# A change to a kernel

A Trainium2 kernel in Tile for eight cores. Each change is traced through the code before it is run; then its result is given, and at the end why.

## The inputs

From the reference program:

~~~python
D_MODEL = 1024
BATCH = 1
SEQ = 1024
DEPTH = 2
HEAD_DIM = 64
A_HEADS = 6
A_NOPE = 64
A_ROPE = 32
A_V = 64
Q_LORA = 768
KV_LORA = 256
ROPE_THETA = 10000.0
B_HEADS = 6
DILATED_PATTERNS = ((128, 1), (512, 4), (2048, 16))
C_HEADS = 4
IDX_HEADS = 8
IDX_DIM = 64
TOPK_MAX = 256
Q_BLOCK = 128
A_WIDTH = A_HEADS * A_V
B_WIDTH = B_HEADS * HEAD_DIM
C_WIDTH = C_HEADS * HEAD_DIM
MIX_WIDTH = A_WIDTH + B_WIDTH + C_WIDTH
N_ALIBI = B_HEADS + C_HEADS
SPLIT_SIZES = (Q_LORA, KV_LORA, A_ROPE,
               B_WIDTH, B_WIDTH, B_WIDTH,
               C_WIDTH, C_WIDTH, C_WIDTH,
               IDX_HEADS * IDX_DIM, IDX_DIM, IDX_HEADS,
               MIX_WIDTH)
IN_WIDTH = sum(SPLIT_SIZES)
SPLIT_POINTS = [int(v) for v in np.cumsum(SPLIT_SIZES)[:-1]]
ALPHA = (2 * DEPTH) ** 0.25
BETA = (8 * DEPTH) ** -0.25
kernel_name = "hybrid_mla_dilated_dsa_deepnorm"
F32 = jnp.float32
_drawn_inputs = setup_float32
def setup_float32(seed: int = 0) -> dict:
    key = jax.random.key(0)
    ks = jax.random.split(key, 14)
    nrm = jax.random.normal
    return {
        "x": nrm(ks[0], (BATCH, SEQ, D_MODEL), F32),
        "c": nrm(ks[1], (BATCH, D_MODEL), F32),
        "w_ada": nrm(ks[2], (DEPTH, D_MODEL, 3 * D_MODEL), F32) * (0.1 * D_MODEL ** -0.5),
        "b_ada": nrm(ks[3], (DEPTH, 3 * D_MODEL), F32) * 0.02,
        "w_in": nrm(ks[4], (DEPTH, D_MODEL, IN_WIDTH), F32) * D_MODEL ** -0.5,
        "q_norm_g": 1.0 + 0.02 * nrm(ks[5], (DEPTH, Q_LORA), F32),
        "kv_norm_g": 1.0 + 0.02 * nrm(ks[6], (DEPTH, KV_LORA), F32),
        "w_uq": nrm(ks[7], (DEPTH, Q_LORA, A_HEADS * (A_NOPE + A_ROPE)), F32) * Q_LORA ** -0.5,
        "w_uk": nrm(ks[8], (DEPTH, KV_LORA, A_HEADS * A_NOPE), F32) * KV_LORA ** -0.5,
        "w_uv": nrm(ks[9], (DEPTH, KV_LORA, A_HEADS * A_V), F32) * KV_LORA ** -0.5,
        "w_out": nrm(ks[10], (DEPTH, MIX_WIDTH, D_MODEL), F32) * (BETA * MIX_WIDTH ** -0.5),
        "ln_g": 1.0 + 0.02 * nrm(ks[11], (DEPTH, D_MODEL), F32),
        "ln_b": 0.02 * nrm(ks[12], (DEPTH, D_MODEL), F32),
    }
def setup_float32(seed=0):
    import zlib
    import numpy as np
    out = dict(_drawn_inputs(seed))
    spreads = {}
    factors = {'b_ada': 6.647, 'q_norm_g': 8.0, 'kv_norm_g': 8.0, 'w_uq': 2.985, 'w_uk': 3.328}
    for name, (base, spread) in spreads.items():
        noise = np.random.default_rng([zlib.crc32(name.encode()), seed]).standard_normal(out[name].shape)
        drawn = base * np.exp(spread * noise) if base else spread * noise
        out[name] = __import__('jax').numpy.asarray(drawn.astype(out[name].dtype))
    for name, factor in factors.items():
        out[name] = (out[name] * factor).astype(out[name].dtype)
    return out
def setup_inputs():
    return {k: jnp.asarray(v).astype(jnp.bfloat16) for k, v in setup_float32(0).items()}
~~~

## The kernel

This version passes the check below. Parts that the changes do not touch are left out, as marked.

~~~python
import math
from contextlib import ExitStack
from concourse.libnrt import PhysicalAddress, get_dma_mask_from_physical, logical_to_physical_core_id
import numpy as np
import ml_dtypes
import concourse.bass as bass
from concourse import mybir
F32 = mybir.dt.float32
F16 = mybir.dt.float16
BF16 = mybir.dt.bfloat16
OP = mybir.AluOpType
ACTF = mybir.ActivationFunctionType
AX = mybir.AxisListType
ALPHA = 4.0 ** 0.25
ASC = 96.0 ** -0.5
SLOPES = [2.0 ** (-8.0 * i / 10) for i in range(1, 11)]
GROUPS = [list(range(8))]
NBIS = 6
def input_shard_spec():
    r8 = ("core_a", "core_b", "hbm")
    return {
        "x": (None, r8, None),
        "w_ada": (None, None, r8),
        "b_ada": (None, r8),
    }
def _tables():
    S = 1024
# ... lines 28 to 33 left out
    cm = np.where(dist >= 0, 0.0, -1e30).astype(ml_dtypes.bfloat16).reshape(8, 128, S)
    def btab(d, slope, neg):
        mult = ((d >= 0) & (d <= 128)) * 1.0 + ((d >= 0) & (d <= 512) & (d % 4 == 0)) + ((d >= 0) & (d % 16 == 0))
        return np.where(mult > 0, np.log(np.maximum(mult, 1)) - slope * d, neg)
# ... lines 38 to 58 left out
def kernel(tc, ins, outs):
# ... lines 60 to 70 left out
    with ExitStack() as st:
        cpool = st.enter_context(tc.sbuf_pool(name="const", bufs=1))
# ... lines 73 to 75 left out
        ap1 = st.enter_context(tc.sbuf_pool(name="act1", bufs=1))
        ap2 = st.enter_context(tc.sbuf_pool(name="act2", bufs=2))
# ... lines 78 to 82 left out
        mm = nc.tensor.matmul
        def S_tile():
            return psS.tile([128, 1024], F32, name="S", tag="S")
        def v3(t):
            return t[:].rearrange("p (a b) -> p a b", b=128)
        def T_tile(dt=F16, w=1024):
            return psT.tile([128, w], dt, name="T", tag="T")
        def M_tile():
            return psM.tile([128, 512], F32, name="M", tag="M")
        pe_only = [None]
        def pe_manual(on, also=()):
            if on:
                pe_only[0] = tc.manual_schedule(engines={mybir.EngineType.PE, *also})
                pe_only[0].__enter__()
            else:
                pe_only[0].__exit__(None, None, None)
        wz = cpool.tile([128, 128], BF16, name="wz")
        nc.vector.memset(wz[:], 0.0)
        def warm(n):
            w = M_tile()
            for _ in range(n):
                mm(v3(w), wz[:], wz[:].unsqueeze(1).to_broadcast([128, 4, 128]), start=True, stop=True)
        def core_slice(t):
            return t[bass.ds(pid, 1), :, :].rearrange("o p n -> (o p) n")
        vecb = cpool.tile([48, 128], BF16, name="vecb")
        nc.vector.memset(vecb[:], 0.0)
        idf = cpool.tile([128, 128], F32, name="idf")
        wada = [w1.tile([128, 8, 384], BF16, name="wada0", tag="wo")]
# ... lines 111 to 119 left out
        xb = ap1.tile([128, 1024], BF16, name="xb", tag="th")
        nc.sync.dma_start(out=xb[:], in_=ins["x"][0, :, :])
        CH = {
# ... lines 123 to 126 left out
        ORDER = ["x1", "x0", "ckv", "cq0", "cq1", "kb", "vb", "qb", "kc", "vc", "qc", "g0", "g1", "g2"]
        def after(tile_, src):
            if src is None:
                nc.gpsimd.memset(tile_, 0.0)
            else:
                nc.scalar.copy(tile_, src)
        def load_w(l, d=None, names=ORDER, gates={}):
            d = {} if d is None else d
            for n in names:
                c0, n_ = CH[n]
                w = wpool.tile([128, 8, 384], BF16, name="wc", tag="wc")
# ... lines 138 to 141 left out
                if n == "x0" and l == 0:
                    cs_ = cpool.tile([128, 32], F32, name="cs")
                    nc.sync.dma_start(out=cs_[:], in_=core_slice(t_cs))
                    d["cs"] = cs_
                if n == "ckv":
                    up = d["up"] = w1.tile([128, 10, 576], BF16, name="wup", tag="wup")
# ... lines 148 to 152 left out
                if n == "cq1":
# ... lines 154 to 156 left out
                    nc.sync.dma_start(out=up[:, 0:6, :], in_=ins["w_uq"][l].rearrange("(k p) n -> p k n", p=128))
            return d
        def load_w_late(l, d, gate):
            wo = w1.tile([128, 8, 1024], BF16, name="wo", tag="wo")
            after(wo[0:1, 0, 0:1], gate)
            nc.sync.dma_start(out=wo[:], in_=ins["w_out"][l].rearrange("(k p) n -> p k n", p=128))
            lng = w1.tile([128, 1024], BF16, name="lng", tag="lng")
            lnb = w1.tile([128, 1024], BF16, name="lnb", tag="lnb")
            after(lnb[0:1, 0:1], None)
            nc.sync.dma_start(out=lng[:], in_=ins["ln_g"][l:l + 1, :].to_broadcast([128, 1024]))
            nc.sync.dma_start(out=lnb[:], in_=ins["ln_b"][l:l + 1, :].to_broadcast([128, 1024]))
            d.update(wo=wo, lng=lng, lnb=lnb)
        idb = cpool.tile([128, 128], BF16, name="idb")
        nc.vector.tensor_copy(idb[:], idf[:])
        idh = cpool.tile([128, 128], F16, name="idh")
        nc.vector.tensor_copy(idh[:], idf[:])
        ones = cpool.tile([128, 128], F32, name="ones")
        nc.vector.memset(ones[:], 1.0)
        mhalf = cpool.tile([128, 1], F32, name="mhalf")
        nc.vector.memset(mhalf[:], -0.5)
        dsl = cpool.tile([128, 4, 128], F16, name="dsl")
        for h in range(4):
            nc.gpsimd.tensor_scalar(dsl[:, h, :], idf[:], SLOPES[6 + h], 0.0, OP.mult, OP.add)
        iot = cpool.tile([128, 8], F32, name="iot")
        for j in range(8):
            nc.gpsimd.memset(iot[:, j:j + 1], float(j))
        pe_manual(True)
        warm(7)
        vt = psT.tile([128, 48], BF16, name="vt", tag="T")
        nc.tensor.transpose(vt[:], vecb[:], idb[0:48, 0:48])
        vec = cpool.tile([128, 48], F32, name="vec")
        nc.vector.tensor_copy(vec[:], vt[:])
        sc_t = cpool.tile([128, 8], F32, name="sc_t")
# ... lines 190 to 192 left out
        sc2 = cpool.tile([128, 8, 2], F16, name="sc2")
        nc.vector.tensor_copy(sc2[:, :, 0], sc_t[:])
        nc.vector.tensor_sub(sc2[:, :, 1], sc_t[:], sc2[:, :, 0])
        def open_exchange(l):
            gi, gcv, K1, Q1, KQ, V = [gp.tile(sh_, F16, name=n_, tag=n_) for n_, sh_ in (
                ("gi", [128, 8, 128]), ("gcv", [128, 8, 512]), ("K1", [128, 8, 2, 128]), ("Q1", [128, 8, 2, 128]), ("KQ", [64, 8, 2, 128]), ("V", [128, 8, 128]))]
            ma = cpool.tile([128, 8, 3], F32, name="mod_all%d" % l)
            cm = tc.collective(replica_groups=GROUPS, shared_outs=[gi[:], gcv[:], K1[:], Q1[:], KQ[:], V[:], ma[:]], sems=7)
            return cm, cm.__enter__(), ma, (gi, gcv, K1, Q1, KQ, V)
        def calc_mod(l, cc, ma):
            pm = psM.tile([128, 3, 2], F32, name="pm", tag="M")
            for j in range(3):
                for k in range(8):
                    mm(pm[:, j, :], wada[l][:, k, j * 128:(j + 1) * 128], sc2[:, k, :], start=(k == 0), stop=(k == 7))
            me = cpool.tile([128, 3], F32, name="mod_me%d" % l)
            mt = cpool.tile([128, 3], F32, name="mod_t%d" % l)
            nc.vector.tensor_add(mt[:], pm[:, :, 0], vec[:, 8 + 3 * l:11 + 3 * l])
            nc.vector.tensor_add(me[:], mt[:], pm[:, :, 1])
            cc.remote_dma_broadcast_einops(ma[:], me[:], remote_sem=cc.sems[6], repeat="R p f -> S p R f")
            cc.wait_inc(cc.sems[6], 16, acquire=[ma[:]])
            m = cpool.tile([128, 24], F32, name="modc%d" % l)
            nc.vector.tensor_copy(m[:], ma[:].rearrange("p r j -> p (r j)"))
            nc.vector.tensor_scalar(m[:, 8:24], m[:, 8:24], 1.0, None, OP.add)
            if l == 1:
                t = cpool.tile([128, 8], F32, name="lnmod")
                nc.vector.tensor_mul(t[:], vec[:, 38:46], m[:, 8:16])
                nc.vector.tensor_add(m[:, 0:8], m[:, 0:8], t[:])
                nc.vector.tensor_mul(m[:, 8:16], m[:, 8:16], vec[:, 30:38])
            return m, me
        exch = [open_exchange(0), None]
        mod0, me0 = calc_mod(0, exch[0][1], exch[0][2])
        modc = [mod0, None]
        ax = ap1.tile([128, 1024], F32, name="ax", tag="ax")
        nc.gpsimd.tensor_scalar(ax[:], xb[:], ALPHA, 0.0, OP.mult, OP.add)
        xsrc = xb
        W = load_w(0, None, ORDER[:4], {"x0": me0[0:1, 0:1], "up": me0[0:1, 1:2], "ckv": me0[0:1, 2:3], "cq0": me0[0:1, 1:2]})
        cmA = cpool.tile([128, 1024], BF16, name="cmA")
        def load_tables(gate):
            after(cmA[0:1, 0:1], gate)
            nc.sync.dma_start(out=cmA[:], in_=core_slice(t_cm))
            after(tb1[0:1, 0:1], gate)
            nc.sync.dma_start(out=tb1[:], in_=core_slice(t_t1))
            nc.sync.dma_start(out=tb2[:], in_=core_slice(t_t2))
            nc.sync.dma_start(out=nd[:], in_=core_slice(t_nd))
            nc.sync.dma_start(out=fl[:], in_=core_slice(t_fl))
        fl = cpool.tile([128, 17 + 6 * NBIS], F32, name="fl")
        tb1 = cpool.tile([128, 1024], F32, name="tb1")
        tb2 = cpool.tile([128, 2560], F16, name="tb2")
        nd = cpool.tile([128, 1024], F16, name="nd")
        def rstd_of(ss, n, eps, tag, eng=nc.vector):
            r = sm.tile([128, 1], F32, name="r" + tag, tag="r" + tag)
            eng.tensor_scalar(r[:], ss, 1.0 / n, eps, OP.mult, OP.add)
            r2 = sm.tile([128, 1], F32, name="q" + tag, tag="q" + tag)
            nc.gpsimd.tensor_tensor(r2[:], r[:], mhalf[:], OP.pow)
            return r2
        mK1 = gp.tile([128, 8, 2, 128], F16, name="mK1", tag="mK1")
        mQ1 = gp.tile([128, 8, 2, 128], F16, name="mQ1", tag="mQ1")
        krp = ap1.tile([128, 1, 96], F16, name="krp", tag="krp")
        qrp = ap1.tile([128, 6, 96], F16, name="qrp", tag="qrp")
        qiz = cpool.tile([128, 8, 128], F16, name="qiz")
        qcz = cpool.tile([128, 4, 128], F16, name="qcz")
# ... lines 254 to 260 left out
        for l in range(2):
            full_lo = l == 0
            mc = modc[l]
            hf = ap2.tile([128, 8, 128], F32, name="hf", tag="Sm")
            hh = ap1.tile([128, 8, 128], F16, name="hh", tag="hh")
            hl = ap1.tile([128, 8, 128], BF16, name="hl", tag="hl")
            xtb = [psT.tile([128, 4, 128], BF16 if l == 0 else F32, name="xt", tag="T") for _ in range(2)]
            for k in range(8):
                nc.tensor.transpose(xtb[k // 4][:, k % 4, :], xsrc[:, k * 128:(k + 1) * 128], idb[:] if l == 0 else idf[:])
            if l == 0:
                warm(8)
            def hmod(dst, k):
                if k < 4:
                    nc.vector.tensor_scalar(dst[:, k, :], xtb[k // 4][:, k % 4, :], mc[:, 8 + k:9 + k], mc[:, k:k + 1], OP.mult, OP.add)
                else:
                    nc.scalar.activation(dst[:, k, :], xtb[k // 4][:, k % 4, :], ACTF.Identity, scale=mc[:, 8 + k:9 + k], bias=mc[:, k:k + 1])
            for k in range(8):
                hmod(hh, k)
            def low_part():
                for k in range(8):
                    hmod(hf, k)
                for k in range(2):
                    ks = slice(k * 4, k * 4 + 4)
                    (nc.vector if k == 0 else nc.gpsimd).tensor_tensor(hl[:, ks, :], hf[:, ks, :], hh[:, ks, :], OP.subtract)
            if l == 0:
                low_part()
            def gt_(shape, name, dt=F16):
                return gp.tile(shape, dt, name=name, tag=name)
# ... lines 289 to 291 left out
            mV = gt_([128, 8, 128], "mV")
            cc_cm, cc, _, (gi, gcv, K1, Q1, KQ, V) = exch[l]
            def row_proj(o, w, c0, n, lo=False):
                steps = [(hh, k) for k in range(8)] + ([(hl, k) for k in range(8)] if lo else [])
                for i, (h, k) in enumerate(steps):
                    mm(o, h[:, k, :], w[:, k, c0:c0 + n], start=(i == 0), stop=(i == len(steps) - 1))
            def col_proj(o, wf, lo=False, gap=0):
                steps = [(hh, k) for k in range(8)] + ([(hl, k) for k in range(8)] if lo else [])
                for i, (h, k) in enumerate(steps):
                    if i == 8 and gap:
                        warm(gap)
                    mm(o, wf(k), h[:, k, :], start=(i == 0), stop=(i == len(steps) - 1))
            def rope(dst, src, nh, eng=nc.vector):
                t1 = ap1.tile([128, 6, 32], F32, name="rp1", tag="rp1")
                t2 = ap1.tile([128, 6, 32], F32, name="rp2", tag="rp2")
                cs = cst
                cb = cs[:, 0:16].unsqueeze(1).to_broadcast([128, nh, 16])
                sb = cs[:, 16:32].unsqueeze(1).to_broadcast([128, nh, 16])
                eng.tensor_tensor(t1[:, 0:nh, 0:16], src[:, :, 0:16], cb, OP.mult)
                eng.tensor_tensor(t1[:, 0:nh, 16:32], src[:, :, 0:16], sb, OP.mult)
                eng.tensor_tensor(t2[:, 0:nh, 0:16], src[:, :, 16:32], sb, OP.mult)
                eng.tensor_tensor(t2[:, 0:nh, 16:32], src[:, :, 16:32], cb, OP.mult)
                eng.tensor_tensor(dst[:, 0:nh, 64:80], t1[:, 0:nh, 0:16], t2[:, 0:nh, 0:16], OP.subtract)
                eng.tensor_tensor(dst[:, 0:nh, 80:96], t1[:, 0:nh, 16:32], t2[:, 0:nh, 16:32], OP.add)
            up = W["up"]
            sh = ap1.tile([128, 3, 128], F16, name="sh", tag="sh")
            sl = ap1.tile([128, 3, 128], F16, name="sl", tag="sl")
            def stg(ps_, scale, eng=nc.vector):
                nc.scalar.mul(sh[:], ps_[:, 0:3, :], scale)
                if eng is nc.gpsimd:
                    sf = ap1.tile([128, 3, 128], F32, name="sf", tag="th")
                    nc.scalar.mul(sf[:], ps_[:, 0:3, :], scale)
                    nc.gpsimd.tensor_tensor(sl[:], sf[:], sh[:], OP.subtract)
                    return
                nc.vector.scalar_tensor_tensor(sl[:], ps_[:, 0:3, :], scale, sh[:], OP.mult, OP.subtract)
            cst = cst if l else W["cs"]
            pe_manual(False)
            ms = tc.manual_schedule(engines={mybir.EngineType.Pool, mybir.EngineType.PE, mybir.EngineType.DVE})
            ms.__enter__()
            def send_all(i, g, m):
                cc.remote_dma_broadcast_einops(g[:], m[:], remote_sem=cc.sems[i], repeat="R p f -> S p R f")
                cc.wait_inc(cc.sems[i], 16, acquire=[g[:]])
            def send_a2a(i, g, m):
                if len(g.shape) == 4:
                    ga, ma = g[:].rearrange("p r a b -> p r (a b)"), m[:].rearrange("p r a b -> p r (a b)")
                else:
                    ga, ma = g[:], m[:]
                cc.remote_dma_broadcast_einops(ga, ma, remote_sem=cc.sems[i], rearrange="R p S f -> S p R f")
                cc.wait_inc(cc.sems[i], 16, acquire=[g[:]])
            w = W["x1"]
            pk = M_tile()
            col_proj(pk[0:64, 0:128], lambda k: w[:, k, 256:320], lo=full_lo, gap=6)
            nc.scalar.copy(mi[0:64, :], pk[0:64, 0:128])
            nc.vector.tensor_copy(mi[64:128, :], pk[0:64, 0:128])
            send_all(0, gi, mi)
            if l == 0:
                load_w(0, W, ORDER[4:7], {"cq1": None, "kb": None, "vb": None})
                load_tables(None)
                load_w(0, W, ORDER[7:12])
            pw = M_tile()
            row_proj(pw[:, 0:8], w, 320, 8, lo=full_lo)
            wi = sm.tile([128, 8], F32, name="wi", tag="wi")
            nc.vector.tensor_copy(wi[:], pw[:, 0:8])
            if l == 1:
                low_part()
            pk = M_tile()
            for t in range(4):
                ww = W["x0"] if t < 2 else W["x1"]
                col_proj(v3(pk)[:, t, :], lambda k: ww[:, k, (t % 2) * 128:(t % 2) * 128 + 128], lo=full_lo)
            nc.scalar.copy(qiz[0:64, 0:8:2, :], v3(pk)[0:64, :, :])
            nc.scalar.copy(qiz[64:128, 1:8:2, :], v3(pk)[64:128, :, :])
            dg = ap1.tile([128, 8, 128], F16, name="dg", tag="yT")
            for h in range(8):
                nc.gpsimd.tensor_scalar(dg[:, h, :], idh[:], wi[:, h:h + 1], 1.0, OP.mult, OP.mult)
            w = W["ckv"]
            pc = M_tile()
            row_proj(pc[:, 0:288], w, 0, 288, lo=True)
            rope(krp, pc[:, 256:288].unsqueeze(1), 1)
            junk = ap2.tile([128, 1024], F16, name="junk", tag="Pt")
            ss = sm.tile([128, 1], F32, name="ss", tag="ss")
            nc.scalar.activation(junk[:, 0:256], pc[:, 0:256], ACTF.Square, accum_out=ss[:])
            rk = rstd_of(ss[:], 256, 1e-6, "k")
            ckn = ap2.tile([128, 768], F32, name="ckn", tag="Sm")
            nc.vector.tensor_scalar(ckn[:, 0:256], pc[:, 0:256], rk[:], None, OP.mult)
            score = ap1.tile([128, 1024], F32, name="score", tag="score")
            mx2 = sm.tile([128, 2], F32, name="mx2", tag="mx2")
            mn2 = sm.tile([128, 2], F32, name="mn2", tag="mn2")
            rls, pss = {}, {}
            def sc_l(n):
                half, pr = n // 4, n % 4
                L = S_tile()
                for j in range(2):
                    mm(v3(L)[:, j * 4:(j + 1) * 4, :], qiz[:, pr * 2 + j, :], gi[:, half * 4:half * 4 + 4, :], start=True, stop=True)
                rl = rls[n] = ap2.tile([128, 1024], F16, name="rl", tag="P")
                if n % 3 == 2:
                    nc.vector.tensor_scalar(rl[:], L[:], 0.0, None, OP.max)
                else:
                    nc.scalar.activation(rl[:], L[:], ACTF.Relu)
            def sc_acc(n):
                half, pr = n // 4, n % 4
                if pr == 0:
                    pss[half] = psT.tile([128, 512], F32, name="ps", tag="T")
                ps = pss[half]
                for j in range(2):
                    mm(ps[:], dg[:, pr * 2 + j, :], rls[n][:, j * 512:(j + 1) * 512], start=(pr == 0 and j == 0), stop=(pr == 3 and j == 1))
                if pr == 3:
                    hs = slice(half * 512, half * 512 + 512)
                    nc.vector.tensor_reduce(mn2[:, half:half + 1], ps[:], AX.X, OP.min)
                    nc.vector.tensor_tensor_reduce(score[:, hs], ps[:], cmA[:, hs], 1.0, -1e30, OP.add, OP.max, mx2[:, half:half + 1])
            dgf = ap2.tile([128, 8, 128], F32, name="dgf", tag="Sm")
            for t in range(8):
                nc.gpsimd.tensor_scalar(dgf[:, t, :], idf[:], mc[:, 16 + t:17 + t], 1.0, OP.mult, OP.mult)
            sc_l(0)
            sc_l(1)
            pt = T_tile()
            nc.tensor.transpose(pt[0:96, 0:128], krp[:, 0, :], idh[:])
            nc.scalar.copy(mK1[64:96, 0:6, 1, :], pt[64:96, 0:128].unsqueeze(1).to_broadcast([32, 6, 128]))
            ptf = psT.tile([128, 2, 128], F32, name="ptf", tag="T")
            for k in range(2):
                nc.tensor.transpose(ptf[:, k, :], ckn[:, k * 128:(k + 1) * 128], idf[:])
            ck_f = ap1.tile([128, 2, 128], F32, name="ck_f", tag="th")
            ck_h = ap1.tile([128, 2, 128], F16, name="ck_h", tag="ckh")
            ck_l = ap1.tile([128, 2, 128], BF16, name="ck_l", tag="ckl")
            for k in range(2):
# ... lines 416 to 421 left out
            pkn = psS.tile([128, 8, 128], F32, name="pkn", tag="S")
            for t in range(3):
                i = 0
                for c_ in (ck_h, ck_l):
                    for k in range(2):
                        mm(pkn[:, t, :], up[:, 6 + k, t * 128:(t + 1) * 128], c_[:, k, :], start=(i == 0), stop=(i == 3))
                        i += 1
            stg(pkn, 1.0)
# ... lines 430 to 434 left out
            nc.gpsimd.tensor_copy(mK1[64:128, 1:6:2, 0, :], sl[64:128, :, :])
            pv = M_tile()
            i = 0
            for c_ in (ck_h, ck_l):
                for k in range(2):
                    mm(pv[:, 0:384], c_[:, k, :], up[:, 8 + k, 0:384], start=(i == 0), stop=(i == 3))
                    i += 1
            nc.scalar.copy(mV[:, 0:6, 0:64], pv[:, 0:384].rearrange("p (a b) -> p a b", b=64))
# ... lines 443 to 446 left out
            if l == 1:
                ax = ap1.tile([128, 1024], F32, name="ax", tag="ax")
                nc.gpsimd.tensor_tensor(ax[:], xsrc[:], ln0[0][:], OP.mult)
                nc.gpsimd.tensor_tensor(ax[:], ax[:], ln0[1][:], OP.add)
                nc.gpsimd.tensor_scalar(ax[:], ax[:], ALPHA, 0.0, OP.mult, OP.add)
            upn = w1.tile([128, 6, 384], BF16, name="upn", tag="upn")
            nc.gpsimd.tensor_copy(upn[:].rearrange("p k (h b) -> p k h b", b=64), up[:, 0:6, :].rearrange("p k (h b) -> p k h b", b=96)[:, :, :, 0:64])
            gb = ap1.tile([128, 1024], F32, name="gb", tag="gb")
            def gate_row(q):
                pg = M_tile()
                for t in range(4):
                    mm(pg[:, t * 128:(t + 1) * 128], ones[:], dgf[:, q * 4 + t, :], start=True, stop=True)
                nc.scalar.mul(gb[:, q * 512:(q + 1) * 512], pg[:], 0.5)
            mx = sm.tile([128, 1], F32, name="mx", tag="mx")
            mn = sm.tile([128, 1], F32, name="mn", tag="mn")
            rng = sm.tile([128, 1], F32, name="rng", tag="rng")
            thr = sm.tile([128, 1], F32, name="thr", tag="thr")
            nc.vector.tensor_max(mx[:], mx2[:, 0:1], mx2[:, 1:2])
            nc.vector.tensor_tensor(mn[:], mn2[:, 0:1], mn2[:, 1:2], OP.min)
# ... lines 466 to 470 left out
            inv = sm.tile([128, 1], F32, name="inv", tag="inv")
            nc.vector.reciprocal(inv[:], rng[:])
            nbi = sm.tile([128, 1], F32, name="nbi", tag="nbi")
            nc.vector.scalar_tensor_tensor(nbi[:], mn[:], -1.0, inv[:], OP.mult, OP.mult)
            s16 = ap1.tile([128, 1024], F16, name="s16", tag="yT")
            nc.scalar.activation(s16[:], score[:], ACTF.Relu, scale=inv[:], bias=nbi[:])
            kK = fl[:, 11 + nq:14 + nq]
            lv = sm.tile([128, 2, 3], F32, name="lv", tag="lv")
            nc.vector.tensor_copy(lv[:, 0, :], q3[:, nq - 3:nq])
            cnt = sm.tile([128, NBIS, 3], F32, name="cnt", tag="cnt")
            tb = sm.tile([128, 3], F32, name="tb", tag="tb")
            ind = sm.tile([128, 3], F32, name="ind", tag="ind")
            nab = sm.tile([128, 1], F32, name="nab", tag="nab")
            junk8 = ap1.tile([128, 1024], BF16, name="junk8", tag="junk8")
            junk9 = ap1.tile([128, 1024], BF16, name="junk9", tag="y")
            dd = sm.tile([128, 1], F32, name="dd", tag="dd")
            def search_round(k):
                t, t_ = lv[:, k % 2, :], lv[:, (k + 1) % 2, :]
                nc.scalar.activation(junk9[:], s16[:], ACTF.Sign, bias=t[:, 0:1], accum_out=cnt[:, k, 0:1])
                for j in (1, 2):
                    nc.vector.tensor_scalar(junk8[:], s16[:], t[:, j:j + 1], None, OP.is_ge, OP.add, accum_out=cnt[:, k, j:j + 1])
                nc.vector.tensor_add(tb[:], t, q3[:, 3 * (NBIS + k):3 * (NBIS + k) + 3])
                nc.vector.scalar_tensor_tensor(ind[:], cnt[:, k, :], 1.0, kK, OP.mult, OP.is_ge, accum_out=nab[:])
                nc.vector.scalar_tensor_tensor(t_, q3[:, 3 * k:3 * k + 3], nab[:], tb[:], OP.mult, OP.add)
            def finish_search():
                wl = q3[:, 3 * NBIS - 2:3 * NBIS - 1]
                nc.vector.scalar_tensor_tensor(thr[:], wl, -0.5, lv[:, NBIS % 2, 1:2], OP.mult, OP.add)
                hi = sm.tile([128, 1], F32, name="hi", tag="hi")
# ... lines 499 to 501 left out
                cl = sm.tile([128, NBIS, 3], F32, name="cl", tag="cl")
                chi = sm.tile([128, 1], F32, name="chi", tag="chi")
# ... lines 504 to 507 left out
                sw = ap2.tile([128, 1024], F32, name="sw", tag="Sm")
# ... lines 509 to 511 left out
                m8 = sm.tile([128, 8], F32, name="m8", tag="m8")
# ... lines 513 to 515 left out
                oh = sm.tile([128, 8], F32, name="oh", tag="oh")
# ... lines 517 to 520 left out
                dl = sm.tile([128, 1], F32, name="dl", tag="dl")
                nc.vector.scalar_tensor_tensor(dl[:], dd[:], 1.0 - 2.0 ** -20, thr[:], OP.mult, OP.add)
                selm = ap1.tile([128, 1024], F16, name="selm", tag="junk8")
                nc.vector.tensor_scalar(selm[:], score[:], dl[:], 30000.0, OP.is_lt, OP.mult)
                yield selm
            cqs = ap2.tile([128, 768], F32, name="cqs", tag="Sm")
            gq = w1.tile([128, 768], BF16, name="gq", tag="lng")
            after(gq[0:1, 0:1], None)
            nc.sync.dma_start(out=gq[:], in_=ins["q_norm_g"][l:l + 1, :].to_broadcast([128, 768]))
            ss2 = sm.tile([128, 2], F32, name="ss2", tag="ss2")
            junk = ap2.tile([128, 1024], F16, name="junk", tag="Pt")
            search_round(0)
            for i in range(2):
                p_ = M_tile()
                row_proj(p_[:, 0:384], W["cq%d" % i], 0, 384, lo=True)
                nc.scalar.activation(junk[:, 0:384], p_[:, 0:384], ACTF.Square, accum_out=ss2[:, i:i + 1])
                nc.scalar.copy(cqs[:, i * 384:(i + 1) * 384], p_[:, 0:384])
# ... lines 538 to 540 left out
            ssq = sm.tile([128, 1], F32, name="ssq", tag="ssq")
# ... lines 542 to 544 left out
            def put_b(name, m1, j, scale):
                pk = M_tile()
                for t in range(3):
                    col_proj(v3(pk)[:, t, :], lambda k: W[name][:, k, t * 128:(t + 1) * 128])
                sb_ = ap2.tile([128, 3, 128], F16, name="sb_", tag="sb_")
                nc.scalar.mul(sb_[:], v3(pk)[:, 0:3, :], scale)
                nc.gpsimd.tensor_copy(m1[0:64, 6, 0, :], sb_[0:64, 0, :])
                nc.gpsimd.tensor_copy(m1[0:64, 7, 0, :], sb_[64:128, 0, :])
                mq = mKQ[:, :, j, :].rearrange("p (a b) f -> p a b f", b=2)
                for t in range(2):
                    nc.gpsimd.tensor_copy(mq[:, 2 * t, :, :], sb_[0:64, 1 + t, :].unsqueeze(1).to_broadcast([64, 2, 128]))
                    nc.gpsimd.tensor_copy(mq[:, 2 * t + 1, :, :], sb_[64:128, 1 + t, :].unsqueeze(1).to_broadcast([64, 2, 128]))
            search_round(3)
            put_b("kb", mK1, 0, 1.0)
            search_round(4)
            pv = M_tile()
            row_proj(pv[:, 0:384], W["vb"], 0, 384)
            pvv = pv[:, 0:384].rearrange("p (a b) -> p a b", b=64)
            nc.scalar.copy(mV[:, 6:8, 0:64], pvv[:, 0:2, :])
            nc.scalar.copy(mV[:].rearrange("p (a b) f -> p a b f", b=2)[:, :, :, 64:128], pvv[:, 2:6, :].unsqueeze(2).to_broadcast([128, 4, 2, 64]))
            send_a2a(1, K1, mK1)
            send_a2a(2, V, mV)
            if l == 0:
                load_w(0, W, ORDER[12:], {"g1": None})
            else:
                load_w_late(l, W, None)
            cq_h = ap1.tile([128, 6, 128], F16, name="cq_h", tag="cth")
            cq_l = ap1.tile([128, 6, 128], BF16, name="cq_l", tag="ctl")
            ptf = psS.tile([128, 8, 128], F32, name="ptq", tag="S")
            gate_row(0)
            gate_row(1)
            for k in range(6):
                nc.tensor.transpose(ptf[:, k, :], cqs[:, k * 128:(k + 1) * 128], idf[:])
            nc.scalar.copy(cq_h[:], ptf[:, 0:6, :])
            nc.vector.tensor_sub(cq_l[:], ptf[:, 0:6, :], cq_h[:])
            search_round(5)
            put_b("qb", mQ1, 1, -0.125)
            fin = finish_search()
            next(fin)
            next(fin)
            pr_ = M_tile()
            for k in range(6):
                mm(pr_[:, 0:192].rearrange("p (h b) -> p h b", b=32), cq_h[:, k, :], up[:, k, :].rearrange("p (h b) -> p h b", b=96)[:, :, 64:96], start=(k == 0), stop=(k == 5))
            prs = ap1.tile([128, 6, 32], F32, name="prs", tag="th")
            nc.scalar.mul(prs[:], pr_[:, 0:192].rearrange("p (h b) -> p h b", b=32), -ASC)
            rope(qrp, prs, 6, nc.gpsimd)
            pqn = psS.tile([128, 8, 128], F32, name="pqn", tag="S")
            for t in range(3):
                i = 0
                for c_ in (cq_h, cq_l):
                    for k in range(6):
                        mm(pqn[:, t, :], upn[:, k, t * 128:(t + 1) * 128], c_[:, k, :], start=(i == 0), stop=(i == 11))
                        i += 1
            pk = M_tile()
            for t in range(2):
                col_proj(v3(pk)[:, t, :], lambda k: W["kc"][:, k, t * 128:(t + 1) * 128])
            nc.scalar.copy(mcv[:, 0:256], pk[:, 0:256])
            pv = M_tile()
            row_proj(pv[:, 0:256], W["vc"], 0, 256)
            nc.scalar.copy(mcv[:, 256:512], pv[:, 0:256])
# ... lines 605 to 616 left out
            selm = next(fin)
            send_a2a(3, Q1, mQ1)
            send_a2a(4, KQ, mKQ)
            send_all(5, gcv, mcv)
            cc_cm.__exit__(None, None, None)
            if l == 0:
                load_w_late(l, W, None)
                wada1 = wpool.tile([128, 8, 384], BF16, name="wada1", tag="wc")
                after(wada1[0:1, 0, 0:1], None)
                wada.append(wada1)
            pk = M_tile()
            for t in range(2):
                col_proj(v3(pk)[:, t, :], lambda k: W["qc"][:, k, t * 128:(t + 1) * 128])
            for j in range(2):
                js = slice(64 * j, 64 * j + 64)
                nc.scalar.mul(qcz[js, j:4:2, :], v3(pk)[js, 0:2, :], -0.125)
            gt = ap1.tile([128, 1024], F32, name="gt", tag="gt")
            g_ps = {}
            def gate(i, part=0, parts=1):
                g0, gn = [(0, 384), (384, 384), (768, 256)][i]
                if part == 0:
                    g_ps[i] = M_tile()
                p_ = g_ps[i]
                steps = [(hh, k) for k in range(8)]
                n = len(steps) // parts
                for j in range(part * n, part * n + n):
                    h, k = steps[j]
                    mm(p_[:, 0:gn], h[:, k, :], W["g%d" % i][:, k, 0:gn], start=(j == 0), stop=(j == len(steps) - 1))
                if part < parts - 1:
                    return
                th = ap1.tile([128, 384], F32, name="th", tag="th")
                hs = slice(g0, g0 + gn)
                nc.scalar.activation(th[:, 0:gn], p_[:, 0:gn], ACTF.Tanh, scale=0.5)
                nc.vector.scalar_tensor_tensor(gt[:, hs], th[:, 0:gn], 1.0, p_[:, 0:gn], OP.add, OP.mult)
            gate(0)
            gate(1)
# ... lines 653 to 658 left out
            os1, or1, os2, or2 = [gp.tile([128, 8, 64], F32, name=n, tag=n) for n in ("os1", "or1", "os2", "or2")]
            qsel = ap1.tile([64, 4, 128], F16, name="qsel", tag="qsel")
            qa = ap1.tile([64, 4, 128], F16, name="qa", tag="qa")
            y = ap1.tile([128, 1024], F16, name="y", tag="y")
            gv = gt[:].rearrange("p (a b) -> p a b", b=64)
            yv = y[:].rearrange("p (a b) -> p a b", b=64)
            o2 = ap1.tile([128, 4, 64], F32, name="o2", tag="o2")
            yT = ap1.tile([128, 8, 128], F16, name="yT", tag="yT")
            so = [None]
            wo16 = W["wo"][:].bitcast(F16)
            def mk1(b):
                def scores(o, r0, r1):
                    mm(o, Q1[:, b, 0, :], K1[:, r0:r1, 0, :], start=True, stop=False)
                    mm(o, Q1[0:96, b, 1, :], K1[0:96, r0:r1, 1, :], start=False, stop=True)
                def store(o, ri):
                    nc.vector.tensor_scalar(os1[:, b, :], o, ri, None, OP.mult)
                return b + 1, scores, lambda: tb1[:, (7 - b) * 128:1024], lambda r: V[:, r, 0:64], store
            def mk2(u):
                nb = 2 * u + 2
                off = sum((2 * v + 2) * 128 for v in range(u))
                def scores(o, r0, r1):
                    mm(o, qsel[:, u, :], KQ[:, r0:r1, 0, :], start=True, stop=True)
                def store(o, ri):
                    nc.vector.scalar_tensor_tensor(os2[:, 2 * u:2 * u + 2, :], o.unsqueeze(1).to_broadcast([128, 2, 64]), ri, fl[:, 2 * u:2 * u + 2].unsqueeze(2).to_broadcast([128, 2, 64]), OP.mult, OP.mult)
                return nb, scores, lambda: tb2[:, off:off + nb * 128], lambda r: V[:, r, 64:128], store
            def mk3(h):
                def scores(o, r0, r1):
                    mm(o, qcz[:, h, :], gcv[:, r0:r1, (h // 2) * 128:(h // 2) * 128 + 128], start=True, stop=False)
                    mm(o, dsl[:, h, :], nd[:, r0 * 128:r1 * 128].rearrange("p (a b) -> p a b", b=128), start=False, stop=True)
                def store(o, ri):
                    hs = slice(768 + h * 64, 832 + h * 64)
                    nc.vector.scalar_tensor_tensor(y[:, hs], o, ri, gt[:, hs], OP.mult, OP.mult)
                return 8, scores, lambda: selm[:], lambda r: gcv[:, r, 256 + h * 64:320 + h * 64], store
            units = [mk1(b) for b in range(8)] + [mk2(u) for u in range(4)] + [mk3(h) for h in range(4)]
            N = len(units)
            ctx = [{} for _ in range(N)]
            def st_s(i):
                nb, scores, mask, vfn, store = units[i]
                S = ctx[i]["S"] = S_tile()
                for r0 in range(0, nb, 4):
                    r1 = min(nb, r0 + 4)
                    scores(v3(S)[:, r0:r1, :], r0, r1)
            def st_max(i):
                nb, scores, mask, vfn, store = units[i]
                wd = nb * 128
                Sm = ctx[i]["Sm"] = ap2.tile([128, 1024], F32, name="Sm", tag="Sm")
                mx_ = ctx[i]["mx"] = sm.tile([128, 1], F32, name="mxh", tag="mxh")
                nc.vector.tensor_tensor_reduce(Sm[:, 0:wd], ctx[i]["S"][:, 0:wd], mask(), 1.0, 3e38, OP.add, OP.min, mx_[:])
            def st_exp(i):
                wd = units[i][0] * 128
                P = ctx[i]["P"] = ap2.tile([128, 1024], F16, name="P", tag="P")
                rs = ctx[i]["rs"] = s4.tile([128, 1], F32, name="rs", tag="rs")
                nc.scalar.activation(P[:, 0:wd], ctx[i]["Sm"][:, 0:wd], ACTF.Exp, bias=ctx[i]["mx"][:], scale=-1.0, accum_out=rs[:])
            def st_t(i):
                pt = ctx[i]["pt"] = T_tile()
                for r in range(units[i][0]):
                    nc.tensor.transpose(pt[:, r * 128:(r + 1) * 128], ctx[i]["P"][:, r * 128:(r + 1) * 128], idh[:])
            def st_rec(i):
                ri = ctx[i]["ri"] = s4.tile([128, 1], F32, name="ri", tag="ri")
                nc.vector.reciprocal(ri[:], ctx[i]["rs"][:])
            def st_ev(i, eng):
                wd = units[i][0] * 128
                PT = ctx[i]["PT"] = ap2.tile([128, 1024], F16, name="PT", tag="Pt")
                if eng is nc.scalar:
                    nc.scalar.copy(PT[:, 0:wd], ctx[i]["pt"][:, 0:wd])
                else:
                    nc.vector.tensor_copy(PT[:, 0:wd], ctx[i]["pt"][:, 0:wd])
            def st_o(i):
                nb, scores, mask, vfn, store = units[i]
                o = ctx[i]["o"] = M_tile()
                for r in range(nb):
                    mm(o[:, 0:64], ctx[i]["PT"][:, r * 128:(r + 1) * 128], vfn(r), start=(r == 0), stop=(r == nb - 1))
            def st_out(i):
                units[i][4](ctx[i]["o"][:, 0:64], ctx[i]["ri"][:])
            def y_tr(k0, k1):
                pt = psS.tile([128, 1024], F16, name="yt", tag="S") if k0 == 0 else T_tile()
                for k in range(k0, k1):
                    nc.tensor.transpose(pt[:, k * 128:(k + 1) * 128], y[:, k * 128:(k + 1) * 128], idh[:])
                nc.scalar.copy(yT[:, k0:k1, :], v3(pt)[:, k0:k1, :])
            def y_mm(half, k0, k1):
                if so[0] is None:
                    so[0] = S_tile()
                hs = slice(half * 512, half * 512 + 512)
                for k in range(k0, k1):
                    mm(so[0][:, hs], yT[:, k, :], wo16[:, k, hs], start=(k == 0), stop=(k == 7))
            ET = mybir.EngineType
            WSC = {9: (0,), 10: (1,), 11: (2,), 12: (3,), 13: (4,), 14: (5,), 15: (6,)} if l == 0 else {c_ + 2: (c_,) for c_ in range(8)}
            ms = tc.manual_schedule(engines={ET.Pool, ET.PE, ET.DVE, ET.Activation})
            ms.__enter__()
            cco_cm = tc.collective(replica_groups=GROUPS, shared_outs=[or1[:], or2[:]], sems=2)
            cc = cco_cm.__enter__()
            kqv = KQ[:].rearrange("p (u b) a f -> p u b a f", b=2)
            for u in range(4):
                nc.gpsimd.tensor_scalar(qsel[:, u, :], kqv[:, u, 0, 1, :], fl[0:64, 2 * u:2 * u + 1], 1.0, OP.mult, OP.mult)
                nc.gpsimd.tensor_scalar(qa[:, u, :], kqv[:, u, 1, 1, :], fl[0:64, 2 * u + 1:2 * u + 2], 1.0, OP.mult, OP.mult)
            nc.gpsimd.tensor_tensor(qsel[:], qsel[:], qa[:], OP.add)
            st_s(0)
            for i in range(N + 3):
# ... lines 757 to 760 left out
                if 0 <= i - 3 < N:
                    if i - 3 == N - 1:
                        orv = or2[:].rearrange("p (a b) f -> p a b f", b=2)
                        nc.vector.tensor_tensor(o2[:], orv[:, :, 0, :], orv[:, :, 1, :], OP.add)
                        nc.vector.tensor_tensor(yv[:, 8:12, :], o2[:], gv[:, 8:12, :], OP.mult)
# ... lines 766 to 772 left out
                if 0 <= i - 2 < N:
                    st_rec(i - 2)
                    st_ev(i - 2, nc.vector if i % 2 else nc.scalar)
                if i < N:
                    st_exp(i)
                if i == 14:
                    nc.vector.tensor_tensor(yv[:, 0:8, :], or1[:], gv[:, 0:8, :], OP.mult)
                if i == 16:
                    y_tr(0, 4)
                if i == 17:
                    y_mm(0, 0, 4)
                if 0 <= i - 3 < N:
                    st_out(i - 3)
                if l == 0 and 3 <= i < 5:
                    gate(2, i - 3, 2)
                for c_ in WSC.get(i, ()):
                    nc.gpsimd.tensor_tensor(wo16[:, c_, :], W["wo"][:, c_, :], gb[:], OP.mult)
                if i - 3 == 7:
                    send_a2a(0, or1, os1)
                    if l == 0:
                        load_w(1, Wn, ORDER[2:3], {"ckv": None, "up": None})
                if i - 3 == 11:
                    send_a2a(1, or2, os2)
                    if l == 0:
                        load_w(1, Wn, ORDER[3:], {"cq0": None, "cq1": None})
                if i == 17:
                    cco_cm.__exit__(None, None, None)
            if l == 0:
                nc.vector.tensor_tensor(wo16[:, 7, :], W["wo"][:, 7, :], gb[:], OP.mult)
            y_mm(1, 0, 4)
            y_tr(6, 8)
            y_mm(0, 4, 6)
            y_mm(1, 4, 6)
            y_mm(0, 6, 8)
            y_mm(1, 6, 8)
            ms.__exit__(None, None, None)
            pe_manual(True, (ET.DVE,) if l == 1 else ())
            if l == 0:
                exch[1] = open_exchange(1)
                modc[1] = calc_mod(1, exch[1][1], exch[1][2])[0]
                warm(15)
            z = ap2.tile([128, 1024], F32, name="z", tag="Sm")
            zj = ap2.tile([128, 1024], F16, name="zj", tag="P")
            sz = sm.tile([128, 4], F32, name="sz", tag="sz")
            for half in range(2):
                hs = slice(half * 512, half * 512 + 512)
                nc.vector.scalar_tensor_tensor(z[:, hs], so[0][:, hs], 1.0, ax[:, hs], OP.mult, OP.add, accum_out=sz[:, half:half + 1])
                nc.scalar.activation(zj[:, hs], z[:, hs], ACTF.Square, accum_out=sz[:, 2 + half:3 + half])
            mean = sm.tile([128, 1], F32, name="mean", tag="mean")
            var = sm.tile([128, 1], F32, name="var", tag="var")
            nc.vector.tensor_scalar(mean[:], sz[:, 0:1], sz[:, 1:2], 1.0 / 1024, OP.add, OP.mult)
            m2 = sm.tile([128, 1], F32, name="m2", tag="m2")
            nc.vector.tensor_mul(m2[:], mean[:], mean[:])
            def centre(half):
                hs = slice(half * 512, half * 512 + 512)
                nc.vector.scalar_tensor_tensor(z[:, hs], z[:, hs], mean[:], W["lng"][:, hs], OP.subtract, OP.mult)
# ... lines 829 to 833 left out
            if l == 0:
# ... lines 835 to 839 left out
                W = Wn
            else:
                xo = ap1.tile([128, 1024], BF16, name="xo", tag="junk8")
# ... lines 843 to 846 left out
                ev = w1.tile([128, 8, 1024], BF16, name="ev", tag="wo")
                with tc.collective(replica_groups=GROUPS, shared_outs=[ev[:]], sems=2) as cc:
                    for arm in tc.SwitchCoreId([mybir.EngineType.Pool]):
                        rank = arm.logical % 8
# ... lines 851 to 853 left out
                        for half in range(2):
                            hs = slice(half * 512, half * 512 + 512)
                            cc.remote_dma(ev[:, rank, hs], xo[:, hs], remote_sem=cc.sems[half], pid=pa.pnc, routing_id=pa.rid, dma_engine_mask=mask)
                        if rank == 0:
                            total = sum(bin(get_dma_mask_from_physical(logical_to_physical_core_id(arm.logical + r, arm.node_id_4), dst)).count("1") for r in range(8))
                            for half in range(2):
                                cc.wait_inc(cc.sems[half], total, acquire=[ev[:, :, half * 512:half * 512 + 512]])
                pe_manual(False)
                with tc.If(pid == 0):
# ... lines 863 to 866 left out
~~~

## The check

Each version is built for the chip and then run in the instruction-level simulator with its race detector on. The run must end, and the outputs must be finite and agree with the reference within bounds. A version can fail by a data race, a semaphore race, a deadlock, NaN or inf, wrong values, a read of memory that it has not written, or a refusal by the build. The simulator fills memory that was never written with NaN and refuses most reads of bytes that still belong to an earlier tile. Tile gives a tile its slot at its first write; tiles of one tag take their slots in the order in which the code first writes them, while other ready work may be reordered; a deadlock over slots is found when the kernel is built.

## Change 1, to the kernel above

~~~diff
--- before.py
+++ after.py
@@ -196,10 +196,10 @@
         def open_exchange(l):
             gi, gcv, K1, Q1, KQ, V = [gp.tile(sh_, F16, name=n_, tag=n_) for n_, sh_ in (
                 ("gi", [128, 8, 128]), ("gcv", [128, 8, 512]), ("K1", [128, 8, 2, 128]), ("Q1", [128, 8, 2, 128]), ("KQ", [64, 8, 2, 128]), ("V", [128, 8, 128]))]
-            ma = cpool.tile([128, 8, 3], F32, name="mod_all%d" % l)
-            cm = tc.collective(replica_groups=GROUPS, shared_outs=[gi[:], gcv[:], K1[:], Q1[:], KQ[:], V[:], ma[:]], sems=7)
+            ma = cpool.tile([128, 8, 3], F32, name="mod_all%d" % l) if l == 0 else None
+            cm = tc.collective(replica_groups=GROUPS, shared_outs=[gi[:], gcv[:], K1[:], Q1[:], KQ[:], V[:]] + ([ma[:]] if l == 0 else []), sems=7 if l == 0 else 6)
             return cm, cm.__enter__(), ma, (gi, gcv, K1, Q1, KQ, V)
-        def calc_mod(l, cc, ma):
+        def calc_mod(l, cc, ma, sem):
             pm = psM.tile([128, 3, 2], F32, name="pm", tag="M")
             for j in range(3):
                 for k in range(8):
@@ -208,8 +208,10 @@
             mt = cpool.tile([128, 3], F32, name="mod_t%d" % l)
             nc.vector.tensor_add(mt[:], pm[:, :, 0], vec[:, 8 + 3 * l:11 + 3 * l])
             nc.vector.tensor_add(me[:], mt[:], pm[:, :, 1])
-            cc.remote_dma_broadcast_einops(ma[:], me[:], remote_sem=cc.sems[6], repeat="R p f -> S p R f")
-            cc.wait_inc(cc.sems[6], 16, acquire=[ma[:]])
+            cc.remote_dma_broadcast_einops(ma[:], me[:], remote_sem=sem, repeat="R p f -> S p R f")
+            cc.wait_inc(sem, 16, acquire=[ma[:]])
+            return me
+        def spread_mod(l, ma):
             m = cpool.tile([128, 24], F32, name="modc%d" % l)
             nc.vector.tensor_copy(m[:], ma[:].rearrange("p r j -> p (r j)"))
             nc.vector.tensor_scalar(m[:, 8:24], m[:, 8:24], 1.0, None, OP.add)
@@ -218,9 +220,10 @@
                 nc.vector.tensor_mul(t[:], vec[:, 38:46], m[:, 8:16])
                 nc.vector.tensor_add(m[:, 0:8], m[:, 0:8], t[:])
                 nc.vector.tensor_mul(m[:, 8:16], m[:, 8:16], vec[:, 30:38])
-            return m, me
+            return m
         exch = [open_exchange(0), None]
-        mod0, me0 = calc_mod(0, exch[0][1], exch[0][2])
+        me0 = calc_mod(0, exch[0][1], exch[0][2], exch[0][1].sems[6])
+        mod0 = spread_mod(0, exch[0][2])
         modc = [mod0, None]
         ax = ap1.tile([128, 1024], F32, name="ax", tag="ax")
         nc.gpsimd.tensor_scalar(ax[:], xb[:], ALPHA, 0.0, OP.mult, OP.add)
@@ -406,6 +409,14 @@
             pt = T_tile()
             nc.tensor.transpose(pt[0:96, 0:128], krp[:, 0, :], idh[:])
             nc.scalar.copy(mK1[64:96, 0:6, 1, :], pt[64:96, 0:128].unsqueeze(1).to_broadcast([32, 6, 128]))
+            gb = ap1.tile([128, 1024], F32, name="gb", tag="gb")
+            def gate_row(q):
+                pg = M_tile()
+                for t in range(4):
+                    mm(pg[:, t * 128:(t + 1) * 128], ones[:], dgf[:, q * 4 + t, :], start=True, stop=True)
+                nc.scalar.mul(gb[:, q * 512:(q + 1) * 512], pg[:], 0.5)
+            gate_row(0)
+            gate_row(1)
             ptf = psT.tile([128, 2, 128], F32, name="ptf", tag="T")
             for k in range(2):
                 nc.tensor.transpose(ptf[:, k, :], ckn[:, k * 128:(k + 1) * 128], idf[:])
@@ -451,12 +462,6 @@
                 nc.gpsimd.tensor_scalar(ax[:], ax[:], ALPHA, 0.0, OP.mult, OP.add)
             upn = w1.tile([128, 6, 384], BF16, name="upn", tag="upn")
             nc.gpsimd.tensor_copy(upn[:].rearrange("p k (h b) -> p k h b", b=64), up[:, 0:6, :].rearrange("p k (h b) -> p k h b", b=96)[:, :, :, 0:64])
-            gb = ap1.tile([128, 1024], F32, name="gb", tag="gb")
-            def gate_row(q):
-                pg = M_tile()
-                for t in range(4):
-                    mm(pg[:, t * 128:(t + 1) * 128], ones[:], dgf[:, q * 4 + t, :], start=True, stop=True)
-                nc.scalar.mul(gb[:, q * 512:(q + 1) * 512], pg[:], 0.5)
             mx = sm.tile([128, 1], F32, name="mx", tag="mx")
             mn = sm.tile([128, 1], F32, name="mn", tag="mn")
             rng = sm.tile([128, 1], F32, name="rng", tag="rng")
@@ -571,8 +576,6 @@
             cq_h = ap1.tile([128, 6, 128], F16, name="cq_h", tag="cth")
             cq_l = ap1.tile([128, 6, 128], BF16, name="cq_l", tag="ctl")
             ptf = psS.tile([128, 8, 128], F32, name="ptq", tag="S")
-            gate_row(0)
-            gate_row(1)
             for k in range(6):
                 nc.tensor.transpose(ptf[:, k, :], cqs[:, k * 128:(k + 1) * 128], idf[:])
             nc.scalar.copy(cq_h[:], ptf[:, 0:6, :])
@@ -745,7 +748,8 @@
             WSC = {9: (0,), 10: (1,), 11: (2,), 12: (3,), 13: (4,), 14: (5,), 15: (6,)} if l == 0 else {c_ + 2: (c_,) for c_ in range(8)}
             ms = tc.manual_schedule(engines={ET.Pool, ET.PE, ET.DVE, ET.Activation})
             ms.__enter__()
-            cco_cm = tc.collective(replica_groups=GROUPS, shared_outs=[or1[:], or2[:]], sems=2)
+            ma1 = cpool.tile([128, 8, 3], F32, name="mod_all1") if l == 0 else None
+            cco_cm = tc.collective(replica_groups=GROUPS, shared_outs=[or1[:], or2[:]] + ([ma1[:]] if l == 0 else []), sems=3 if l == 0 else 2)
             cc = cco_cm.__enter__()
             kqv = KQ[:].rearrange("p (u b) a f -> p u b a f", b=2)
             for u in range(4):
@@ -787,6 +791,8 @@
                     gate(2, i - 3, 2)
                 for c_ in WSC.get(i, ()):
                     nc.gpsimd.tensor_tensor(wo16[:, c_, :], W["wo"][:, c_, :], gb[:], OP.mult)
+                if l == 0 and i == 12:
+                    calc_mod(1, cc, ma1, cc.sems[2])
                 if i - 3 == 7:
                     send_a2a(0, or1, os1)
                     if l == 0:
@@ -809,7 +815,7 @@
             pe_manual(True, (ET.DVE,) if l == 1 else ())
             if l == 0:
                 exch[1] = open_exchange(1)
-                modc[1] = calc_mod(1, exch[1][1], exch[1][2])[0]
+                modc[1] = spread_mod(1, ma1)
                 warm(15)
             z = ap2.tile([128, 1024], F32, name="z", tag="Sm")
             zj = ap2.tile([128, 1024], F16, name="zj", tag="P")
~~~

### Trace

1. The diff by hunk.
   - `open_exchange`: `ma` and sem 6 exist only for l = 0; layer 1 asks for 6 sems and returns `None` for `ma`.
   - `calc_mod` takes `sem` and returns `me`; the expansion moves to `spread_mod`, which returns `m`.
   - Prologue: the two calls are made in turn.
   - Layer body: `gb`, `gate_row` and its two calls move up between the `krp` transpose and `ptf` (PSUM tag "M", SBUF tag "gb", reads `dgf`, tag "Sm").
   - The second collective gains `ma1` and a third semaphore when l = 0.
   - The unit loop gains `calc_mod(1, cc, ma1, cc.sems[2])` at i = 12 (tag "M", `wada[1]`, `mt`, `me`).
   - Layer end: only `spread_mod(1, ma1)` remains.

2. Python names. In `[gi[:], ... V[:]] + ([ma[:]] if l == 0 else [])` the `None` is never indexed for l = 1. The layer unpacks `cc_cm, cc, _, (...) = exch[l]`, so the `None` lands in `_`. `exch[0][1].sems[6]` has seven semaphores behind it. `me0` is still a tile for the gates of `load_w`, and `mod0` is a single value. `ma1` is defined on both layers and indexed only under `l == 0`. Nothing unbound is left.

3. Who writes what `gate_row` reads? `mm(pg[...], ones[:], dgf[:, q * 4 + t, :])` reads `ones`, set in the prologue, and `dgf`, whose eight Pool `tensor_scalar` lines come before `sc_l(0)` and so before the new position. For q = 0, t = 0 it reads `dgf[:, 0, :]`; for q = 1, t = 3 it reads `dgf[:, 7, :]`, the last one written. The output is four 128-column fp32 pieces, 2 KiB, one bank. Each is a complete `start=True, stop=True` product, so clearing of written bits by a later piece does not damage an earlier one: nothing accumulates. ACT then copies to SBUF. Operands are legal.

4. Can the earlier PE position deadlock? PE is in manual order, so `pg` of q = 0 waits for `dgf` and for an "M" slot. Pool ahead of `dgf` holds the gi exchange, the memset gates of the loads, in layer 1 the `low_part` subtraction, `dg` and the `pow` in `rstd_of`. `dg` needs `wi`, from a projection PE issued earlier; `pow` needs `ss`, from ACT's Square of `pc`, also earlier. None needs PE work after `gate_row`. `dgf` takes the slot of `hf`, whose last readers are the subtractions of `low_part`, on DVE and Pool, placed earlier in both layers.
   The "M" tiles run pw, pk (qi), pc, pg, pg, pv. The count of psM buffers is not printed. Taking even one buffer: the first pg waits for `pc`, whose last reader is the DVE line producing `ckn`; that hangs on `rk`, hence on `pow`, none of them behind `gate_row`. The second pg waits for the ACT multiply of the first. `pv` waits for the second multiply. No cycle appears.

5. Does the move disturb the "Sm" rotation of two? First writes stay hf, ckn, dgf, cqs, sw (with z at the layer end). The reads of `dgf` now end sooner, so `sw`, which follows `cqs`, only has its predecessor released earlier. `cqs` takes the slot of `ckn`, read by transposes that still precede it on PE, or that of `dgf`.

6. `gb` has a single-buffer tag as far as the name act1 with `bufs=1` shows. In layer 1 its first write must wait for layer 0's readers: the WSC multiplies on Pool at i = 9 to 15 and the DVE multiply of chunk 7 after the loop. All are issued before layer 1's first Pool and DVE manual block, so the earlier write waits on finished or independent work. In layer 1 the readers are WSC at i = 2 to 9, later than both calls. At the old place, the removed calls sat between the `ptq` tile and its transposes; those transposes need only `cqs` and `idf`, so no wait was lost with them.

7. The call at i = 12. `pm` accumulates 3 columns pairs × 8 k, `start=(k == 0)`. For j = 1 the `start` clears written bits of the whole bank, per the Trainium skill's PSUM page, including those of j = 0; but group j = 0 has already finished at k = 7, and data bytes remain. j = 2 ends at offset 24 bytes, within one bank. `wada[1]` is `wada1`, appended before the loop. Its load line is not printed: only the gating memset is, so where that DMA stands cannot be read; the verdict does not rest on it. In printed terms its "wc" slot is claimed before the unit loop, and the Wn tiles queue after it, so they wait for it rather than the reverse. Reading it at i = 12 releases that slot earlier for the `ORDER[3:]` load of i = 14.

8. Does PE or DVE block at i = 12? `pm` takes an "M" slot after the unit outputs. `st_out(9)` is traced earlier in trip 12 on DVE, and the `tensor_add` pair follows it. `st_o` lies in left-out lines, but it must be traced no later than the `st_out` of its unit, which reads `ctx[i]["o"]`. An output tile issued before `pm` but read after the adds would hold one slot; the adds themselves need only `pm`, so with the slot count that fits such a tile there is no cycle. `tensor_add(mt, pm, vec)` has one PSUM input, `tensor_add(me, mt, pm)` also one, as the VectorE rule asks.

9. The exchange. Pool's order on each core is: send and wait sem 0 at i = 10, sem 2 at i = 12, sem 1 at i = 14. Every core follows it, each send stands before its wait, and each wait is for 16 on its own semaphore, so increments cannot be swapped between waits. The reused closure `cc` is the second collective in the loop, entered before i = 12 and left at i = 17; `exch[1]` is opened after that exit. `ma1` and `me` are fresh constants written once, so no earlier reader can be overrun by remote data. Pool's stall at i = 12 comes after WSC chunk 3; chunks 4 to 6 still precede the y_mm use that needs k = 4 to 6, ordered by tile dependencies.

10. Who orders `spread_mod(1, ma1)`? It reads `ma1` after `cc.wait_inc(sem, 16, acquire=[ma[:]])`, which names those bytes, and it is traced after the loop. It writes `modc1` before `mc = modc[1]` is read. Its `l == 1` branch uses `vec` columns 30 to 45, written in the prologue. Values are the same formula on the same inputs as before. Space does not grow: `ma` and `ma1` replace the two earlier tiles one for one.

11. Weighing. Every moved read has its writer ahead under the same name, no manual queue gains a cycle, and semaphores are counted one per use. The riskiest new access is the remote write into `ma1` and its later read, closed by the `wait_inc` with `acquire=[ma[:]]` inside the collective that shares `ma1`; a residue of doubt is the unprinted load of `wada1` relative to i = 12. The forecast is a pass.

Verdict before the run: it passes the check (chance of passing: 85 in 100).

### Result

The version deadlocked.

~~~text
concourse.bass_interp.DeadlockException: Deadlock detected!
Tile dgf_1828 (needed by I-1829, InstTensorScalarPtr from kernel.py::406) is waiting for a slot of tag 'Sm' of pool 'act2' (bufs=2); all of that tag's slots are held by ckn_1823, z_1663.
Tile wc_1497 (needed by I-1498, InstDMACopy from kernel.py::140) is waiting for a slot of tag 'wc' (without tag= or offset=, a tile's tag is its name) of pool 'w' (bufs=7); all of that tag's slots are held by wc_1479, wc_1482, wc_1487, wc_1489, wc_1491, wc_1493, wc_1495.
If the tiles on a line above must be live at the same time, raise bufs= for their tag or give some of them another tag.
Core 0, ins I-1500, InstDMACopy from kernel.py::140 deadlocked waiting for instruction I-1498, InstDMACopy from kernel.py::140 to start in instruction I-1500
Core 0, ins I-1502, InstDMACopy from kernel.py::140 deadlocked waiting for instruction I-1500, InstDMACopy from kernel.py::140 to start in instruction I-1502
Core 0, ins I-1830, InstTensorScalarPtr from kernel.py::406 deadlocked waiting for instruction I-1829, InstTensorScalarPtr from kernel.py::406 to start in instruction I-1830
Core 0, ins I-1831, InstTensorScalarPtr from kernel.py::406 deadlocked waiting for instruction I-1830, InstTensorScalarPtr from kernel.py::406 to start in instruction I-1831
Core 0, ins I-1836, InstTensorScalarPtr from kernels/ti
~~~

## Trying a fix

The message, cut at its end, says that `dgf_1828` cannot start because both "Sm" slots belong to `ckn_1823` and `z_1663`. In layer 1, `z` likely lives on as `xsrc` (left-out lines 835 to 839). Its last reader is then the Pool multiply into `ax`, behind `dgf`, so `dgf` can only take `ckn`'s slot. That slot is freed by the `ptf` transposes. Change 1 put `gate_row(0)` before them; its matmuls read `dgf`, and PE keeps program order, so `dgf` and the transposes wait for each other. Step 4 missed this by giving `dgf` the slot of `hf`. The waiting `wc_1497` is a later weight load, held up by the stall. A repair must let both transposes precede the first `gate_row` matmul. Moving the two calls just behind them keeps the early gate rows.

~~~diff
--- before.py
+++ after.py
@@ -416,9 +416,9 @@
                     mm(pg[:, t * 128:(t + 1) * 128], ones[:], dgf[:, q * 4 + t, :], start=True, stop=True)
                 nc.scalar.mul(gb[:, q * 512:(q + 1) * 512], pg[:], 0.5)
-            gate_row(0)
-            gate_row(1)
             ptf = psT.tile([128, 2, 128], F32, name="ptf", tag="T")
             for k in range(2):
                 nc.tensor.transpose(ptf[:, k, :], ckn[:, k * 128:(k + 1) * 128], idf[:])
+            gate_row(0)
+            gate_row(1)
             ck_f = ap1.tile([128, 2, 128], F32, name="ck_f", tag="th")
             ck_h = ap1.tile([128, 2, 128], F16, name="ck_h", tag="ckh")
~~~

The `ptf` transposes need only `ckn`, `idf` and a "T" slot, so they free `ckn`'s slot, Pool writes `dgf`, and the gate matmuls follow. The "M" tiles keep their order and no space is added. `ax` still waits for `pkn`, which no longer hangs on a blocked `dgf`. The remaining risk is the moved modulation exchange: `ma1` is read after its collective has closed and `exch[1]` has opened, a fault the deadlock could have hidden. The odds still favour a pass. Chance of passing: 80 in 100.

The patched version passed the check.

The run confirms the PE order as the fault and that the new order passes. The message shows that `z_1663` still held a slot. That it lived on as `xsrc` rests on left-out lines, and neither run prints which slot `dgf` took once it could start. The patched version was not run on a chip. The patch cures the fault; the gate rows only come behind two transposes. "A repair must let both transposes precede the first `gate_row` matmul" is too strong: a third "Sm" buffer would also serve, if space allows.

## Why change 1 failed

A tile gets its slot at its first write, as the check states, and gives it up only after its last use, read or write. When every slot of the tag is held, a reader on a manually ordered engine therefore may not stand ahead of the instruction on that engine that must free a slot for its operand. Before the change, the gate calls stood at `ptq`, behind the transposes of `ckn`. PE could run on while `dgf` was still waiting.

On a chip. The build stops while the instructions are being ordered, so no program exists and nothing reaches a chip.

The trace in hindsight. Step 4 went wrong: "`dgf` takes the slot of `hf`, whose last readers are the subtractions of `low_part` ... placed earlier in both layers". That can hold in layer 0 only. Step 5 lists "with z at the layer end" but never carries `z` into layer 1. Transposing `xsrc` with `idf[:]` when l = 1 and building `ax` from it with `ln0` showed that a float32 tile from layer 0 stays live past `dgf`. In layer 1 it is therefore `dgf` that takes `ckn`'s slot next, not `cqs`, as the first of step 5's two alternatives has it. The step also omits the attention units' "Sm" tiles from its list. Step 9's "Pool's stall at i = 12" cannot come from the wait: `cc.wait_inc` by default only declares a count, which later accesses of the `acquire=` buffers wait for; it holds no engine. Step 4's "No cycle appears" and step 11's "no manual queue gains a cycle" fall with the slot claim of step 4. What step 4 says of the Pool work ahead of `dgf` holds; it is `dgf`'s own first write that, in layer 1, needs PE work placed after `gate_row`.

To carry over. When a reader is moved earlier on a manually ordered engine, list which tiles hold its operand's tag slots in each layer, including one carried over from the previous layer. If none of those slots is free by then, check that the instruction that must free one neither stands behind the moved reader on its engine nor waits for work that does.
